# A change to a kernel

A Trainium2 kernel in Tile. Each change is traced through the code before it is run; then its result is given, and at the end why.

## The reference

~~~python
import jax, jax.numpy as jnp
from jax import lax
import numpy as np
D_MODEL = 1024
BATCH = 1
SEQ = 1024
DEPTH = 1
PLE_DIM = 256
D_FF = 2816
HG_HEADS = 8
HG_DK = 128
HG_DV = 128
HG_WIDTH = HG_HEADS * HG_DK
HG_VWIDTH = HG_HEADS * HG_DV
CHUNK = 64
POOL_WINDOWS = (2, 4, 8, 16)
POOL_GROUPS = 4
POOL_CH = 128
POOL_WIDTH = POOL_GROUPS * POOL_CH
IN_SIZES = (HG_WIDTH, HG_WIDTH, HG_VWIDTH, HG_VWIDTH, POOL_WIDTH, D_MODEL, D_MODEL)
IN_COLS = HG_WIDTH * 2 + HG_VWIDTH * 2 + POOL_WIDTH + 2 * D_MODEL
EPS = 1e-6
kernel_name = "hybrid_hgrn2_pool_macaron_block"
def _rmsnorm(x, g):
    xf = x.astype(jnp.float32)
    y = xf * lax.rsqrt(jnp.mean(xf * xf, axis=-1, keepdims=True) + EPS)
    return (y * g.astype(jnp.float32)).astype(x.dtype)
def _swiglu(h, w1, w3, w2):
    return (jax.nn.silu(h @ w1) * (h @ w3)) @ w2
def _hgrn2_chunked(q, k, v, log_f):
    B, S, H, DK = q.shape
    DV = v.shape[-1]
    n_chunks = S // CHUNK
    def to_chunks(t):
        return t.reshape(B, n_chunks, CHUNK, H, t.shape[-1]).transpose(1, 0, 3, 2, 4)
    qc, kc, vc, gc = to_chunks(q), to_chunks(k), to_chunks(v), to_chunks(log_f)
    causal = jnp.tril(jnp.ones((CHUNK, CHUNK), dtype=bool))[:, :, None]
    def step(state, inp):
        qb, kb, vb, gb = inp
        G = jnp.cumsum(gb, axis=2)
        diff = G[:, :, :, None, :] - G[:, :, None, :, :]
        decay = jnp.exp(jnp.where(causal, diff, -jnp.inf))
        scores = jnp.einsum('bhtk,bhsk,bhtsk->bhts', qb, kb, decay)
        o_intra = jnp.einsum('bhts,bhsv->bhtv', scores, vb)
        o_inter = jnp.einsum('bhtk,bhkv->bhtv', qb * jnp.exp(G), state)
        G_last = G[:, :, -1:, :]
        k_dec = kb * jnp.exp(G_last - G)
        new_state = (jnp.exp(G_last[:, :, 0, :])[..., None] * state
                     + jnp.einsum('bhsk,bhsv->bhkv', k_dec, vb))
        return new_state, o_intra + o_inter
    state0 = jnp.zeros((B, H, DK, DV), jnp.float32)
    _, oc = lax.scan(step, state0, (qc, kc, vc, gc))
    return oc.transpose(1, 0, 3, 2, 4).reshape(B, S, H, DV)
def _causal_multiscale_pool(u):
    B, S, G, C = u.shape
    uf = u.astype(jnp.float32)
    cs = jnp.concatenate([jnp.zeros((B, 1, G, C), jnp.float32), jnp.cumsum(uf, axis=1)], axis=1)
    pos = jnp.arange(1, S + 1, dtype=jnp.float32)
    outs = []
    for g, w in enumerate(POOL_WINDOWS):
        csg = cs[:, :, g]
        upper = csg[:, 1:]
        lower = jnp.concatenate([jnp.zeros((B, w - 1, C), jnp.float32), csg[:, :S - w + 1]], axis=1)
        count = jnp.minimum(pos, float(w))[None, :, None]
        outs.append((upper - lower) / count - uf[:, :, g])
    return jnp.stack(outs, axis=2).astype(u.dtype)
def _normal(key, shape, fan_in):
    return jax.random.normal(key, shape, jnp.float32) * (fan_in ** -0.5)
def _gain(key, shape):
    return 1.0 + 0.02 * jax.random.normal(key, shape, jnp.float32)
def setup_inputs(seed: int = 0) -> dict:
    key = jax.random.key(seed)
    ks = jax.random.split(key, 26)
    L = DEPTH
    return {
        "x": jax.random.normal(ks[0], (BATCH, SEQ, D_MODEL), jnp.float32),
        "p": jax.random.normal(ks[1], (DEPTH, BATCH, SEQ, PLE_DIM), jnp.float32),
        "ffn1_norm": _gain(ks[2], (L, D_MODEL)),
        "ffn1_w1": _normal(ks[3], (L, D_MODEL, D_FF), D_MODEL),
        "ffn1_w3": _normal(ks[4], (L, D_MODEL, D_FF), D_MODEL),
        "ffn1_w2": _normal(ks[5], (L, D_FF, D_MODEL), D_FF),
        "mix_norm": _gain(ks[6], (L, D_MODEL)),
        "w_in": _normal(ks[7], (L, D_MODEL, IN_COLS), D_MODEL),
        "hgrn_lb": 0.1 * jax.random.normal(ks[8], (L + 1, HG_WIDTH), jnp.float32),
        "hgrn_onorm": _gain(ks[9], (L, HG_VWIDTH)),
        "w_branch_a": _normal(ks[10], (L, HG_VWIDTH, D_MODEL), HG_VWIDTH),
        "pool_w": _normal(ks[11], (L, POOL_GROUPS, POOL_CH, POOL_CH), POOL_CH),
        "pool_scale": _gain(ks[12], (L, POOL_WIDTH)),
        "w_branch_b": _normal(ks[13], (L, POOL_WIDTH, D_MODEL), POOL_WIDTH),
        "w_out": _normal(ks[14], (L, D_MODEL, D_MODEL), D_MODEL),
        "ffn2_norm": _gain(ks[15], (L, D_MODEL)),
        "ffn2_w1": _normal(ks[16], (L, D_MODEL, D_FF), D_MODEL),
        "ffn2_w3": _normal(ks[17], (L, D_MODEL, D_FF), D_MODEL),
        "ffn2_w2": _normal(ks[18], (L, D_FF, D_MODEL), D_FF),
        "ple_norm": _gain(ks[19], (L, D_MODEL)),
        "ple_w_gate": _normal(ks[20], (L, D_MODEL, D_MODEL), D_MODEL),
        "ple_w_proj": _normal(ks[21], (L, PLE_DIM, D_MODEL), PLE_DIM),
        "ple_post_norm": _gain(ks[22], (L, D_MODEL)),
        "final_norm": _gain(ks[23], (D_MODEL,)),
    }
def reference(x, p, ffn1_norm, ffn1_w1, ffn1_w3, ffn1_w2, mix_norm, w_in, hgrn_lb, hgrn_onorm,
              w_branch_a, pool_w, pool_scale, w_branch_b, w_out, ffn2_norm, ffn2_w1, ffn2_w3,
              ffn2_w2, ple_norm, ple_w_gate, ple_w_proj, ple_post_norm, final_norm):
    B, S, _ = x.shape
    split_points = [int(v) for v in np.cumsum(IN_SIZES)[:-1]]
    lb_all = jnp.cumsum(jax.nn.softmax(hgrn_lb.astype(jnp.float32), axis=0), axis=0)
    for i in range(DEPTH):
        h = _rmsnorm(x, ffn1_norm[i])
        x = x + 0.5 * _swiglu(h, ffn1_w1[i], ffn1_w3[i], ffn1_w2[i])
        h = _rmsnorm(x, mix_norm[i])
        proj = h @ w_in[i]
        q_r, f_r, i_r, og_r, pool_r, ga_r, gb_r = jnp.split(proj, split_points, axis=-1)
        lb = lb_all[i]
        f = lb + (1.0 - lb) * jax.nn.sigmoid(f_r.astype(jnp.float32))
        log_f = jnp.log(f).reshape(B, S, HG_HEADS, HG_DK)
        k = (1.0 - f).reshape(B, S, HG_HEADS, HG_DK)
        q = jax.nn.silu(q_r.astype(jnp.float32)).reshape(B, S, HG_HEADS, HG_DK)
        v = i_r.astype(jnp.float32).reshape(B, S, HG_HEADS, HG_DV)
        o = _hgrn2_chunked(q, k, v, log_f).astype(x.dtype)
        o = _rmsnorm(o, hgrn_onorm[i].reshape(HG_HEADS, HG_DV)) * jax.nn.silu(og_r.reshape(B, S, HG_HEADS, HG_DV))
        y_a = o.reshape(B, S, HG_VWIDTH) @ w_branch_a[i]
        u = pool_r.reshape(B, S, POOL_GROUPS, POOL_CH)
        pooled = _causal_multiscale_pool(u)
        mixed = jnp.einsum('bsgc,gcd->bsgd', pooled, pool_w[i]).reshape(B, S, POOL_WIDTH) * pool_scale[i]
        y_b = mixed @ w_branch_b[i]
        y = jax.nn.sigmoid(ga_r) * y_a + jax.nn.sigmoid(gb_r) * y_b
        x = x + y @ w_out[i]
        h = _rmsnorm(x, ffn2_norm[i])
        x = x + 0.5 * _swiglu(h, ffn2_w1[i], ffn2_w3[i], ffn2_w2[i])
        gate = jax.nn.sigmoid(_rmsnorm(x, ple_norm[i]) @ ple_w_gate[i])
        e = _rmsnorm(p[i] @ ple_w_proj[i], ple_post_norm[i])
        x = x + gate * e
    return _rmsnorm(x, final_norm)
_drawn_inputs = setup_inputs
def setup_inputs(seed=0):
    import zlib
    import numpy as np
    out = dict(_drawn_inputs(seed))
    spreads = {}
    factors = {'ffn1_norm': 6.679,
     'mix_norm': 4.826,
     'hgrn_lb': 8.0,
     'hgrn_onorm': 99.517,
     'pool_scale': 79.926,
     'ffn2_norm': 27.494,
     'ple_norm': 200.0,
     'ple_post_norm': 200.0,
     'final_norm': 24.628}
    for name, (base, spread) in spreads.items():
        noise = np.random.default_rng([zlib.crc32(name.encode()), seed]).standard_normal(out[name].shape)
        drawn = base * np.exp(spread * noise) if base else spread * noise
        out[name] = __import__('jax').numpy.asarray(drawn.astype(out[name].dtype))
    for name, factor in factors.items():
        out[name] = (out[name] * factor).astype(out[name].dtype)
    return out
~~~

## The kernel

This version passes the check below. Parts that the changes do not touch are left out, as marked.

~~~python
from contextlib import ExitStack
import concourse.bass as bass
import concourse.tile as tile
from concourse import mybir
from concourse._compat import with_exitstack
from concourse.masks import make_identity
F32 = mybir.dt.float32
F32R = mybir.dt.float32r
BF16 = mybir.dt.bfloat16
U32 = mybir.dt.uint32
U16 = mybir.dt.uint16
AF = mybir.ActivationFunctionType
ALU = mybir.AluOpType
P = 128
T = 1024
D = 1024
NT = T // P
KC = D // P
FC = 22
FP = FC // 2
HEADS = 8
NG = 4
HALF = 512
# ... lines 24 to 26 left out
ROOM = {"a": (1024, 28), "w": (1024, 12), "q": (1024, 4), "u": (512, 8), "h": (512, 5)}
BANKS = {"pA": 2, "pB": 2, "pC": 1, "aux": 3}
L, R = slice(0, HALF), slice(HALF, 2 * HALF)
@with_exitstack
def hybrid_block(ctx: ExitStack, tc: tile.TileContext, a: dict, out: bass.AP):
    nc = tc.nc
    const = ctx.enter_context(tc.tile_pool(name="const", bufs=1))
# ... lines 34 to 37 left out
    def name(s):
        n_names[0] += 1
        return f"{s}_{n_names[0]}"
    def t_(tag, s, dt=F32):
        n, bufs = ROOM[tag]
        return sb.tile([P, n], dt, tag=tag, name=name(s), bufs=bufs)
    def bank(tag, s=None):
        return psum.tile([P, HALF], F32, tag=tag, name=name(s or tag), bufs=BANKS[tag])
    def small(s, shape, dt=F32):
        return const.tile(list(shape), dt, tag=s, name=s, bufs=1)
    def in_dram(s, n=HALF):
# ... lines 49 to 54 stand in the diff
        nc.gpsimd.tensor_tensor(o, x, y, ALU.add)
    def pool_sub(o, x, y):
        nc.gpsimd.tensor_tensor(o, x, y, ALU.subtract)
    ident = small("ident", [P, P])
    make_identity(nc, ident)
    mhalf = small("mhalf", [P, NT])
    nc.vector.memset(mhalf, -0.5)
    masks = {}
    for h in LEVELS[:5]:
        n = 64 // h
        m = small(f"mask{h}", [P, n], BF16)
        nc.gpsimd.memset(m, 1.0)
        for sign, base in ((1, 0), (-1, h - 1)):
            nc.gpsimd.affine_select(
                out=m, in_=m, pattern=[[-sign * 2 * h, n]],
# ... lines 70 to 87 stand in the diff
        n = src.shape[1]
        hi, lo = t[:, :n], t[:, HALF : HALF + n]
# ... lines 90 to 101 stand in the diff
        nc.tensor.matmul(ps, ah, bl, start=False, stop=False, **kw)
        nc.tensor.matmul(ps, al, bh, start=False, stop=last, **kw)
    def chunks(t, n=4):
        return [t[:, c * P : (c + 1) * P] for c in range(n)]
    stat_n = [0]
    def rstd(rs, ss, n):
        nc.vector.tensor_scalar(rs, ss, 1.0 / n, EPS, ALU.mult, ALU.add)
        nc.gpsimd.tensor_tensor(rs, rs, mhalf[:, : rs.shape[1]], ALU.pow)
    def stat(s, n=1):
# ... lines 111 to 116 stand in the diff
        for c, b in ((L, b11), (R, b21)):
            split(b, tile_[0][:, c], tile_[1][:, c])
# ... lines 119 to 144 stand in the diff
        ps = bank(tag, "tr")
# ... lines 146 to 245 stand in the diff
        def one(c):
            g, c3 = t_("q", "g"), t_("u", "c3")
            g1, g2 = g[:, L], g[:, R]
            def silu(t):
                nc.scalar.activation(t, t, AF.Silu)
            def on12(t):
                silu(t)
                mul(g2, g2, c3)
                chunk.append((g1, g2))
                if len(chunk) == 2:
                    sums(c // 2)
# ... lines 257 to 260 left out
        def sums(p):
            (a11, a21), (a12, a22) = chunk
            chunk.clear()
            s1, s2, s3, s4 = (t_("h", f"gs{i}") for i in range(4))
            pool_add(s1, a21, a22)
            pool_sub(s2, s1, a11)
            pool_sub(s3, a11, a21)
            pool_sub(s4, a12, s2)
            for n_, t in (
                ("A11", a11), ("A12", a12), ("A22", a22),
                ("S1", s1), ("S2", s2), ("S3", s3), ("S4", s4),
            ):
                c = slice((p % 2) * HALF, (p % 2 + 1) * HALF)
                store(gs[n_][p // 2][:, c], t)
        for c in range(FC):
            one(c)
            if after and c in after:
                after[c]()
        flush()
    QUARTERS = ("B11", "B12", "B21", "B22")
    def ffn_down(x_src, w2, gs, first=None):
        x = [None] * NT
# ... lines 283 to 319 stand in the diff
                    7: ((4 + j, R),), 4: ((4 + j, L),),
                }[i]:
                    xs = x[t][:, d]
                    nc.vector.scalar_tensor_tensor(xs, ps, 0.5, xs, ALU.mult, ALU.add)
            tok((1, 2, 6, 5, 3, 7, 4), lhs, rhs, read, {3: lambda: first(x)} if last and first else {})
        return x
    lbr = small("lbr", [P, 2, HEADS])
    load(lbr, a["hgrn_lb"])
    lmax = small("lmax", [P, HEADS])
    nc.vector.tensor_tensor(lmax, lbr[:, 0, :], lbr[:, 1, :], ALU.max)
    for i in range(2):
# ... lines 331 to 337 stand in the diff
    mul(lb, lex[:, 0, :], lsum)
    lb1 = small("lb1", [P, HEADS])
    nc.vector.tensor_scalar(lb1, lb, -1.0, 1.0, ALU.mult, ALU.add)
    e_dram = [in_dram(f"e_dram{t}", D) for t in range(NT)]
    x_dram = [in_dram(f"x_dram{t}", D) for t in range(NT)]
    gs_dram = {n_: [in_dram(f"gs{n_}_{q}", D) for q in range(6)]
               for n_ in ("A11", "A12", "A22", "S1", "S2", "S3", "S4")}
    def two_halves(s, n):
        return [[in_dram(f"{s}{i}_{half}") for half in range(2)] for i in range(n)]
    v_dram, og_dram, o_dram = (two_halves(s, HEADS) for s in ("v_dram", "og_dram", "o_dram"))
    ga_dram, gb_dram, yb_dram, y_dram = (
        two_halves(s, KC) for s in ("ga_dram", "gb_dram", "yb_dram", "y_dram")
    )
    m_dram = two_halves("m_dram", NG)
    warm = sb.tile([P, HALF], BF16, tag="h", name="warm", bufs=ROOM["h"][1])
    nc.vector.memset(warm, 1.0)
# ... lines 354 to 410 stand in the diff
    w_in = a["w_in"]
    scores = [small(f"score{i}", [P, 4, P]) for i in range(2)]
    for s in scores:
        nc.vector.memset(s, 0.0)
    Q, F, V, OG, PU, GA, GB = 0, 8, 16, 24, 32, 36, 44
    heads = {}
    def qf_pair(h):
        qk, f = [t_("q", "qk") for _ in range(2)], [t_("u", "f") for _ in range(2)]
        heads[h] = qk, f
        def q_(half):
            def go(q):
                k = qk[half][:, R]
                nc.scalar.activation(k, q, AF.Sigmoid)
                mul(q, q, k)
            return go
        def f_(half):
            def go(src):
                nc.scalar.activation(f[half], src, AF.Sigmoid)
                nc.vector.tensor_scalar(
                    f[half], f[half], lb1[:, h : h + 1], lb[:, h : h + 1], ALU.mult, ALU.add
                )
            return go
        run_pair(w_in[Q + h], w_in[F + h], act, (qk[0][:, L], qk[1][:, L], f[1]),
                 q_(0), f_(1), f_(0), q_(1))
    def out_pair(wa, wb, act_, done, n=4):
        c1, c2, c3, c4 = (t_("u", "o") for _ in range(4))
        run_pair(
            wa, wb, act_, (c1, c2, c3),
            lambda s: done(0, 0, c1, c1), lambda s: done(1, 1, c3, c3),
            lambda ps: done(1, 0, c4, ps), lambda s: done(0, 1, c2, c2), n=n,
        )
# ... lines 442 to 447 left out
    def og_pair(h):
        def done(i, half, t, src):
# ... lines 450 to 458 left out
    def gate_pair(at, j, dst):
        def done(i, half, t, src):
            nc.scalar.activation(t, src, AF.Sigmoid)
            store(dst[j + i][half], t)
        out_pair(w_in[at + j], w_in[at + j + 1], act, done)
    pw_split = []
    def pool_group(g, u):
        win = 2 << g
        cur, sh = u, 1
        while sh < win:
            nxt = [t_("h", "pw"), t_("h", "pw")]
            for half in range(2):
                c, n = cur[half], nxt[half]
                add(n[:, sh:], c[:, sh:], c[:, :-sh])
                if half == 0:
                    nc.vector.tensor_copy(n[:, :sh], c[:, :sh])
                else:
# ... lines 476 to 485 stand in the diff
            )
        if not pw_split:
            r = t_("h", "pwr")
            load(r.rearrange("p (g d) -> p g d", g=NG), a["pool_w"].rearrange("g c d -> c g d"))
            pw_split.append(hilo_half(r, "w", "pwhl"))
        wh, wl = pw_split[0]
        gc = slice(g * P, (g + 1) * P)
        for half in range(2):
            ph, pl = hilo_half(u[half], "w", "pb")
# ... lines 495 to 498 left out
    def pool_pair(g):
        got = {}
        def done(i, half, t, src):
            if src is not t:
                nc.scalar.copy(t, src)
            got[i, half] = t
            for k in range(2):
                if (k, 0) in got and (k, 1) in got:
                    pool_group(g + k, [got.pop((k, 0)), got.pop((k, 1))])
        out_pair(w_in[PU + g], w_in[PU + g + 1], act, done)
# ... lines 509 to 511 left out
    def hgrn(h, half):
        qk, f = heads[h][0][half], heads[h][1][half]
        q, k = qk[:, L], qk[:, R]
        qc, kc = chunks(q), chunks(k)
# ... lines 516 to 520 left out
        ps = bank("aux")
# ... lines 522 to 527 left out
        ps = bank("aux")
# ... lines 529 to 534 left out
        at = 0
# ... lines 536 to 542 left out
        for hh in LEVELS:
# ... lines 544 to 565 left out
            by = view(tots[hh], 0, [[1, 2], [2, na], [0, hh]])
            mul(both, both, by)
        need = 4 - half
        ps = bank("aux")
# ... lines 570 to 572 left out
        ps = bank("aux")
# ... lines 574 to 576 left out
        for c, (s_, p_) in enumerate(zip(chunks(t_("h", "st")), chunks(ps))):
# ... lines 578 to 582 left out
            else:
                nc.vector.scalar_tensor_tensor(
                    s_, state, tots[128][:, c : c + 1], p_, ALU.mult, ALU.add
# ... lines 586 to 588 left out
        ps = bank("aux")
        for c, p_ in enumerate(chunks(ps)):
            s_ = befores[c]
# ... lines 592 to 598 stand in the diff
        nc.vector.tensor_tensor(
            q.rearrange("p (c t) -> p c t", c=4), ps.rearrange("p (c t) -> p c t", c=4),
            rs.unsqueeze(2).to_broadcast([P, 4, P]), ALU.mult,
        )
        ps = bank("aux")
        for p_, a_ in zip(chunks(ps), qc):
            nc.tensor.transpose(p_, a_, ident)
# ... lines 606 to 767 stand in the diff
        if n_done[t] < 2:
            return
        rs = stat("rs")
        add(rs, ssf[:, t, 0:1], ssf[:, t, 1:2])
        rstd(rs, rs, D)
        for c in (L, R):
            nc.vector.scalar_tensor_tensor(
                x[t][:, c], x[t][:, c], rs[:, 0:1], gf[:, c], ALU.mult, ALU.mult
            )
# ... lines 777 to 792 stand in the diff
    def cols(w):
        k, c = w.shape
        w = w.reshape(k // (2 * P), 2, P, c // P, P)
        return w.transpose(3, 2, 1, 0, 4).reshape(c // P, P, k)
    def quarters(w):
        k = w.shape[0]
        w = w.reshape(k // (4 * P), 2, 2, P, 2, HALF)
        return w.transpose(0, 2, 4, 3, 1, 5).reshape(k // (4 * P), 4, P, 2 * HALF)
    def w2(w):
        w = np.concatenate([w, w[: 2 * P]]).reshape(6 * 4 * P, D)
        return quarters(w)
    r = {
# ... lines 805 to 812 left out
        "w_branch_b": cols(v["w_branch_b"][0]),
        "w_out": quarters(v["w_out"][0]),
        "ple_w_gate": quarters(v["ple_w_gate"][0]),
        "ple_w_proj": v["ple_w_proj"][0],
        "final_norm": v["final_norm"],
    }
    for n in ("ffn1", "ffn2"):
# ... lines 820 to 827 stand in the diff
    import numpy as np
    from concourse.bass_utils import run_bass_kernel_spmd
    arrays = layout(inputs)
    nc = bacc.Bacc("TRN2", target_bir_lowering=False, num_devices=1)
    aps = {
        k: nc.dram_tensor(
            f"in_{k}_dram", x.shape, mybir.dt.from_np(x.dtype), kind="ExternalInput"
# ... lines 835 to 842 left out
~~~

## The check

Each version is built for the chip and then run in the instruction-level simulator with its race detector on. The run must end, and the outputs must be finite and agree with the reference within bounds. A version can fail by a data race, a semaphore race, a deadlock, NaN or inf, wrong values, a read of memory that it has not written, or a refusal by the build. The simulator fills memory that was never written with NaN and refuses most reads of bytes that still belong to an earlier tile. Tile gives a tile its slot at its first write; tiles of one tag take their slots in the order in which the code first writes them, while other ready work may be reordered; a deadlock over slots is found when the kernel is built. The race detector takes semaphore waits and drains, with what follows from them, as order. Queue order serves between TensorE's matmuls and transposes, except in the row-tile case below; on another engine it does not order a compute instruction's write after an earlier compute instruction's read, whatever the distance. It also counts as data races, when nothing orders them, two engines on one PSUM bank and 32-partition quadrant, reads included; two matmuls from different row tiles of one tiling mode into one bank and quadrant; and two Pool instructions in which different Q7 cores both read or both write the same 16 partitions, the cores being counted from each operand's start partition. A wait on an engine's compute instruction covers its earlier compute instructions. Most reads of SBUF or PSUM bytes last written under another tensor's name are refused, padding included.

## Change 1, to the kernel above

~~~diff
--- before.py
+++ after.py
@@ -49,6 +49,8 @@
         return dram.tile([P, n], F32, name=name(s))
     def add(o, x, y):
         nc.vector.tensor_tensor(o, x, y, ALU.add)
+    def sub(o, x, y):
+        nc.vector.tensor_tensor(o, x, y, ALU.subtract)
     def mul(o, x, y):
         nc.vector.tensor_tensor(o, x, y, ALU.mult)
     def pool_add(o, x, y):
@@ -70,18 +72,16 @@
                 compare_op=ALU.is_ge, fill=0.0, base=base, channel_multiplier=sign,
             )
         masks[h] = m
-    invc = small("invc", [P, NG, 16])
-    for g in range(NG):
-        w = 2 << g
-        for t in range(16):
-            nc.gpsimd.memset(invc[:, g, t : t + 1], 1.0 / min(t + 1, w))
+    invc = small("invc", [P, 16])
+    for t in range(16):
+        nc.gpsimd.memset(invc[:, t : t + 1], 1.0 / (t + 1))
     def split(src, hi, lo):
         nc.scalar.copy(hi, src)
         nc.vector.tensor_tensor(lo, src, hi.bitcast(F32), ALU.subtract)
     def hilo(src, tag, s):
         n = src.shape[1]
-        hi, lo = t_(tag, s + "h", F32R), t_(tag, s + "l", F32R)
-        split(src, hi[:, :n], lo[:, :n])
+        hi, lo = t_(tag, s + "h", F32R)[:, :n], t_(tag, s + "l", F32R)[:, :n]
+        split(src, hi, lo)
         return hi, lo
     def hilo_half(src, tag, s):
         t = t_(tag, s, F32R)
@@ -90,12 +90,13 @@
         split(src, hi, lo)
         return hi, lo
     def halves(hl, m=HALF):
-        return [(hl[0][:, c], hl[1][:, c]) for c in (slice(0, m), slice(m, 2 * m))]
+        n = hl[1].shape[1] // m
+        return [(hl[0][:, c], hl[1][:, c]) for c in (slice(i * m, (i + 1) * m) for i in range(n))]
     def load(dst, src):
         nc.sync.dma_start(out=dst, in_=src)
         return dst
     def store(dst, src):
-        nc.sync.dma_start(out=dst, in_=src)
+        nc.scalar.dma_start(out=dst, in_=src)
     def mm3(ps, ah, al, bh, bl, first, last):
         kw = {"skip_group_check": True}
         nc.tensor.matmul(ps, ah, bh, start=first, stop=False, **kw)
@@ -111,6 +112,10 @@
         return const.tile([P, n], F32, tag=f"{s}{n}", name=name(s), bufs=4)
     def gain_rows(ap, tag="w"):
         return load(t_(tag, "gain"), ap.partition_broadcast(P))
+    gains = small("gains", [P, 4, KC])
+    load(gains, a["gains"])
+    ngains = small("ngains", [P, 3, KC])
+    nc.vector.tensor_scalar(ngains, gains[:, :3, :], -1.0, None, ALU.mult)
     NAMES = ("B11", "B21", "B22", "T1", "T2", "T3", "N4")
     def act_first(act, b11, b21):
         tile_ = t_("a", "x0h", F32R), t_("a", "x0l", F32R)
@@ -119,26 +124,26 @@
         one, two = halves(tile_)
         act["B11"].append(one)
         act["B21"].append(two)
-    def act_second(act, b11, b21, b12, b22):
+    def act_second(act, b11, b21, p12, b22, g, ng):
         t1, t3 = t_("w", "t1"), t_("w", "t3")
-        nc.vector.tensor_tensor(t1[:, L], b12, b11, ALU.subtract)
-        nc.vector.scalar_tensor_tensor(t3[:, L], b12, -1.0, b22, ALU.mult, ALU.add)
+        nc.vector.scalar_tensor_tensor(t1[:, L], p12, g, b11, ALU.mult, ALU.subtract)
+        nc.vector.scalar_tensor_tensor(t3[:, L], p12, ng, b22, ALU.mult, ALU.add)
         act["B22"].append(hilo_half(b22, "a", "x3"))
-        pool_sub(t1[:, R], b22, t1[:, L])
-        pool_sub(t3[:, R], b21, t1[:, R])
+        sub(t1[:, R], b22, t1[:, L])
+        sub(t3[:, R], b21, t1[:, R])
         for t, names in ((t1, ("T1", "T2")), (t3, ("T3", "N4"))):
             for n_, hl in zip(names, halves(hilo(t, "a", "x" + names[0]))):
                 act[n_].append(hl)
     def new_act():
         return {n_: [] for n_ in NAMES}
-    def normed_rows(x, g, ts):
+    def normed_rows(x, ts):
         res = []
         for t in ts:
             xn = t_("a", "xn")
             ss, rs = stat("ss"), stat("rs")
             nc.scalar.activation(xn, x[t], AF.Square, accum_out=ss)
             rstd(rs, ss, D)
-            nc.vector.scalar_tensor_tensor(xn, x[t], rs[:, 0:1], g, ALU.mult, ALU.mult)
+            nc.gpsimd.tensor_scalar(xn, x[t], rs[:, 0:1], None, ALU.mult)
             res.append(xn)
         return res
     def turned(xn, kc, tag="aux"):
@@ -146,100 +151,125 @@
         for t in range(4):
             nc.tensor.transpose(ps[:, t * P : (t + 1) * P], xn[t][:, kc * P : (kc + 1) * P], ident)
         return ps
-    def norm_act(x, g, tr="aux"):
+    def norm_act(x, which, tr="aux"):
         act = new_act()
         b1 = {}
+        g = gains[:, which, :]
+        ng = ngains[:, which, :]
         def first():
-            xn = normed_rows(x, g, range(4))
+            xn = normed_rows(x, range(4))
             for kc in range(KC):
                 ps = turned(xn, kc, tr)
                 b1[kc] = t_(("u", "h")[kc >= 6], "b1")
-                nc.scalar.copy(b1[kc], ps)
+                nc.scalar.mul(b1[kc], ps, g[:, kc : kc + 1])
                 if kc % 2:
                     act_first(act, b1[kc - 1], b1[kc])
         def second():
-            xn = normed_rows(x, g, range(4, 8))
+            xn = normed_rows(x, range(4, 8))
             for kc in range(0, KC, 2):
                 p12 = turned(xn, kc)
                 b22 = t_("h", "b22")
-                nc.scalar.copy(b22, turned(xn, kc + 1))
-                act_second(act, b1[kc], b1[kc + 1], p12, b22)
+                nc.scalar.mul(b22, turned(xn, kc + 1), g[:, kc + 1 : kc + 2])
+                act_second(
+                    act, b1[kc], b1[kc + 1], p12, b22, g[:, kc : kc + 1], ng[:, kc : kc + 1]
+                )
         return act, first, second
-    def prep(wa, wb, n):
-        m = n * P
-        one, two = slice(0, m), slice(m, 2 * m)
-        ra, rb, s = (t_("w", x)[:, : 2 * m] for x in ("ra", "rb", "s1"))
-        load(ra, wa)
-        load(rb, wb)
-        w = {}
-        w["A11"], w["A12"] = halves(hilo(ra, "w", "wa"), m)
-        pool_add(s[:, one], rb[:, one], rb[:, two])
-        pool_sub(s[:, two], s[:, one], ra[:, one])
-        w["S1"], w["S2"] = halves(hilo(s, "w", "ws"), m)
-        w["A22"] = hilo_half(rb[:, two], "w", "wd")
-        pool_sub(rb[:, one], ra[:, one], rb[:, one])
-        pool_sub(rb[:, two], ra[:, two], s[:, two])
-        w["S3"], w["S4"] = halves(hilo(rb, "w", "wt"), m)
-        return w
     SIDES = {
         1: ("A11", "B11"), 2: ("A12", "B21"), 3: ("S4", "B22"), 4: ("A22", "N4"),
         5: ("S1", "T1"), 6: ("S2", "T2"), 7: ("S3", "T3"),
     }
-    def up_pair(w, act, c1, c2, c3, n=4):
+    waiting = []
+    def flush():
+        while waiting:
+            waiting.pop(0)()
+    def pair(wa, wb, act, tiles, on11, on22, on21, on12, n=4):
+        m = n * P
+        one, two = slice(0, m), slice(m, 2 * m)
+        c1, c2, c3 = tiles
+        w = {}
+        def parts(src, s):
+            return halves((hilo if n == 4 else hilo_half)(src, "w", s), m)
         def product(i, ps, start):
             s, b = SIDES[i]
             hi, lo = w[s]
             for k in range(n):
                 c = slice(k * P, (k + 1) * P)
                 mm3(ps, hi[:, c], lo[:, c], *act[b][k], start and k == 0, k == n - 1)
-        pa, pb, pc = bank("pA"), bank("pB"), bank("pC")
+        ra, rb = (t_("w", x)[:, : 2 * m] for x in ("ra", "rb"))
+        load(ra, wa)
+        load(rb, wb)
+        w["A11"], w["A12"] = parts(ra, "wa")
+        pa, pc = bank("pA"), bank("pC")
         product(1, pa, True)
         nc.scalar.copy(c1, pa)
         product(2, pc, True)
         add(c1, c1, pc)
-        yield c1
+        on11(c1)
+        yield
+        s = t_("w", "s1")[:, : 2 * m]
+        pool_add(s[:, one], rb[:, one], rb[:, two])
+        pool_sub(s[:, two], s[:, one], ra[:, one])
+        w["S1"], w["S2"] = parts(s, "ws")
+        w["A22"] = hilo_half(rb[:, two], "w", "wd")
+        pool_sub(rb[:, one], ra[:, one], rb[:, one])
+        pool_sub(rb[:, two], ra[:, two], s[:, two])
+        w["S3"], w["S4"] = parts(rb, "wt")
+        yield
+        flush()
+        pb = bank("pB")
         product(6, pa, False)
         nc.scalar.copy(c2, pa)
         product(5, pb, True)
         product(7, pa, False)
         nc.scalar.copy(c3, pa)
         add(c3, c3, pb)
-        yield c3
-        product(4, pa, False)
-        yield pa
-        product(3, pb, False)
-        add(c2, c2, pb)
-        yield c2
-    waiting = []
-    def flush():
-        while waiting:
-            waiting.pop(0)()
-    def run_pair(wa, wb, act, tiles, on11, on22, on21, on12, n=4):
-        w = prep(wa, wb, n)
-        it = up_pair(w, act, *tiles, n=n)
-        on11(next(it))
-        flush()
-        on22(next(it))
+        on22(c3)
         def rest():
-            on21(next(it))
-            on12(next(it))
+            product(4, pa, False)
+            on21(pa)
+            product(3, pb, False)
+            add(c2, c2, pb)
+            on12(c2)
         waiting.append(rest)
+    def steps(it, n=9):
+        for _ in range(n):
+            if next(it, 0) == 0:
+                return
+    starts, held = [], []
+    def run_pair(*args, **kw):
+        it = pair(*args, **kw)
+        if starts:
+            steps(it, 2)
+            starts.pop()()
+            held.append(it)
+            return
+        steps(it, 1)
+        if held:
+            steps(held.pop())
+        steps(it)
     TOK_TAGS = ("pA", "pA", "pB", "pB"), ("pC", "aux", "aux", "aux")
-    def tok(order, lhs, rhs, read, between={}):
+    def tok(order, lhs, rhs, read, between={}, first=()):
         banks = [None] * 4, [None] * 4
-        for i in order:
-            ls, rs = lhs(i), rhs(i)
+        todo = [(i, q) for q in range(2) for i in first]
+        todo += [(i, None) for i in order if i not in first]
+        for i, q in todo:
+            if q is None:
+                ls, rs = ([p for g in f(i, None) for p in g] for f in (lhs, rhs))
+            else:
+                ls, rs = lhs(i, q), rhs(i, q)
             line = int(i in (2, 5, 3))
-            start = i in (1, 2, 5)
+            start = i in (1, 2, 5) and not q
+            last = q in (None, 1)
             for j in range(4):
                 if start:
                     banks[line][j] = bank(TOK_TAGS[line][j])
                 ps = banks[line][j]
                 c = slice(j * P, (j + 1) * P)
                 for k, ((ah, al), (bh, bl)) in enumerate(zip(ls, rs)):
-                    mm3(ps, ah[:, c], al[:, c], bh, bl, start and k == 0, k == len(ls) - 1)
-                read(i, j, ps)
-            if i in between:
+                    mm3(ps, ah[:, c], al[:, c], bh, bl, start and k == 0, last and k == len(ls) - 1)
+                if last:
+                    read(i, j, ps)
+            if last and i in between:
                 between[i]()
     def ffn_up(act, w1, w3, gs, after=None):
         chunk = []
@@ -283,37 +313,47 @@
         for group in ((0, 1), (2, 3), (4, 5)):
             last = group[-1] == 5
             n = [1 if q == 5 else 2 for q in group]
-            raws = [
-                {b: load(t_("a", "r" + b)[:, : m * HALF], w2[q][i][:, : m * HALF])
-                 for i, b in enumerate(QUARTERS)}
-                for q, m in zip(group, n)
-            ]
-            for r, m in zip(raws, n):
-                t3, t2 = t_("w", "t3")[:, : m * HALF], t_("w", "t2")[:, : m * HALF]
-                pool_sub(t3, r["B22"], r["B12"])
-                pool_sub(r["B12"], r["B12"], r["B11"])
-                pool_sub(t2, r["B22"], r["B12"])
-                r["T1"], r["T2"], r["T3"] = r["B12"], t2, t3
-            if x[0] is None:
-                for t in (0, 4, 1, 5, 2, 6, 3, 7):
-                    x[t] = load(t_("a", "x"), x_src[t])
-            def parts(hls, m):
-                return [p for hl, m_ in zip(hls, m) for p in halves(hl)[:m_]]
-            def lhs(i):
+            raws = [{} for _ in group]
+            def raw(k, b):
+                if b not in raws[k]:
+                    c = slice(0, n[k] * HALF)
+                    raws[k][b] = load(
+                        t_("a", "r" + b)[:, c], w2[group[k]][QUARTERS.index(b)][:, c]
+                    )
+                return raws[k][b]
+            def sums(k):
+                r = raws[k]
+                b11, b12, b21, b22 = (raw(k, b) for b in QUARTERS)
+                t2 = t_("w", "t2")[:, : n[k] * HALF]
+                pool_sub(b11, b12, b11)
+                pool_sub(t2, b22, b11)
+                pool_sub(b12, b22, b12)
+                r["T1"], r["T2"], r["T3"] = b11, t2, b12
+            def parts(hls):
+                return [halves(hl)[:m_] for hl, m_ in zip(hls, n)]
+            def lhs(i, _):
                 res = []
                 for q, m in zip(group, n):
                     s = load(t_("a", "gr")[:, : m * HALF], gs[SIDES[i][0]][q][:, : m * HALF])
                     res.append(hilo(s, "a", "g"))
-                return parts(res, n)
-            def rhs(i):
+                return parts(res)
+            def rhs(i, _):
                 b = SIDES[i][1]
                 res = []
-                for r in raws:
+                for k, r in enumerate(raws):
+                    if b == "T2":
+                        sums(k)
                     if b == "N4":
+                        src = r["B21"]
+                    else:
+                        src = r[b] if b in r else raw(k, b)
+                    res.append(hilo(src, "w", "w2"))
+                    if b == "T2":
                         pool_sub(r["B21"], r["B21"], r["T2"])
-                    src = r["B21"] if b == "N4" else r[b]
-                    res.append(hilo(src, "w", "w2"))
-                return parts(res, n)
+                if i in (1, 5) and x[0 if i == 1 else 4] is None:
+                    for t in range(0 if i == 1 else 4, 4 if i == 1 else 8):
+                        x[t] = load(t_("a", "x"), x_src[t])
+                return parts(res)
             def read(i, j, ps):
                 for t, d in {
                     1: ((j, L),), 2: ((j, L),), 6: ((j, R),), 5: ((4 + j, R),), 3: ((j, R),),
@@ -331,7 +371,7 @@
         nc.vector.tensor_tensor(lbr[:, i, :], lbr[:, i, :], lmax, ALU.subtract)
     lex = small("lex", [P, 2, HEADS])
     nc.scalar.activation(lex, lbr, AF.Exp)
-    lsum = small("lsum", [P, HEADS])
+    lsum = lmax
     add(lsum, lex[:, 0, :], lex[:, 1, :])
     nc.vector.reciprocal(lsum, lsum)
     lb = small("lb", [P, HEADS])
@@ -354,57 +394,68 @@
     ps = bank("pA")
     for _ in range(WARM):
         nc.tensor.matmul(ps, warm[:, :P], warm, start=True, stop=True)
-    pw = [[None, None], [None, None]]
     pw_src = (
         a["p"].rearrange("k p t -> p k t"),
         a["ple_w_proj"].rearrange("(k p) d -> p k d", p=P),
     )
-    for i in range(2):
-        for j in (1, 0):
-            r = t_("w", "pw")
-            load(r.rearrange("p (k n) -> p k n", k=2), pw_src[j][:, :, i * HALF : (i + 1) * HALF])
-            pw[j][i] = halves(hilo(r, "w", "pw"))
-    x = [load(t_("a", "x"), a["x"][t * P : (t + 1) * P, :]) for t in range(4)]
-    gain1 = gain_rows(a["ffn1_norm"])
-    x += [load(t_("a", "x"), a["x"][t * P : (t + 1) * P, :]) for t in range(4, NT)]
+    def pw(j, i, tag):
+        r = t_("w", "pw")
+        load(r.rearrange("p (k n) -> p k n", k=2), pw_src[j][:, :, i * HALF : (i + 1) * HALF])
+        return halves(hilo(r, tag, "pw"))
     e_rs = small("e_rs", [P, NT])
     e_ss = small("e_ss", [P, NT, 2])
-    def embed(ts):
-        for t in ts:
+    def embed(half, ps_):
+        for t in range(4 * half, 4 * half + 4):
             c = slice((t % 4) * P, (t % 4 + 1) * P)
             for d in range(2):
                 ps = bank(("pA", "pB")[d])
                 for k in range(2):
-                    (ph, pl), (wh, wl) = pw[0][t // 4][k], pw[1][d][k]
+                    (ph, pl), (wh, wl) = ps_[k], proj[d][k]
                     mm3(ps, ph[:, c], pl[:, c], wh, wl, k == 0, k == 1)
                 e = t_("u", "e")
                 nc.vector.tensor_copy(e, ps)
                 nc.scalar.activation(ps, ps, AF.Square, accum_out=e_ss[:, t, d : d + 1])
                 store(e_dram[t][:, d * HALF : (d + 1) * HALF], e)
-    act, first, second = norm_act(x, gain1)
-    embed(range(4))
+    def norm_embed(d):
+        c = (L, R)[d]
+        gp = load(t_("u", "gp"), a["ple_post_norm"][c].partition_broadcast(P))
+        for t in range(NT):
+            e = load(t_("u", "e"), e_dram[t][:, c])
+            nc.vector.scalar_tensor_tensor(
+                e, e, e_rs[:, t : t + 1], gp, ALU.mult, ALU.mult
+            )
+            store(e_dram[t][:, c], e)
+    p0 = pw(0, 0, "w")
+    proj = [pw(1, d, "q") for d in range(2)]
+    x = [load(t_("a", "x"), a["x"][t * P : (t + 1) * P, :]) for t in range(4)]
+    p1 = pw(0, 1, "w")
+    x += [load(t_("a", "x"), a["x"][t * P : (t + 1) * P, :]) for t in range(4, NT)]
+    act, first, second = norm_act(x, 0)
+    embed(0, p0)
     first()
-    embed(range(4, NT))
-    second()
+    embed(1, p1)
+    starts.append(second)
     add(e_rs, e_ss[:, :, 0], e_ss[:, :, 1])
     rstd(e_rs, e_rs, D)
-    ffn_up(act, a["ffn1_w1"], a["ffn1_w3"], gs_dram)
+    ffn_up(act, a["ffn1_w1"], a["ffn1_w3"], gs_dram,
+           {4: lambda: norm_embed(0), 8: lambda: norm_embed(1)})
     mix = {}
-    def to_next(gain_ap, src, tr="aux"):
+    def to_next(which, tr="aux"):
         def go(x):
-            g = gain_rows(gain_ap)
-            mix["act"], fst, mix["second"] = norm_act(x, g, tr)
+            mix["act"], fst, mix["second"] = norm_act(x, which, tr)
             fst()
             for t in range(4):
                 store(x_dram[t], x[t])
         return go
     def rest_of(x):
-        mix["second"]()
-        for t in range(4, NT):
-            store(x_dram[t], x[t])
+        def second():
+            mix["second"]()
+            for t in range(4, NT):
+                store(x_dram[t], x[t])
+        starts.append(second)
         return mix["act"]
     x = ffn_down([a["x"][t * P : (t + 1) * P, :] for t in range(NT)], a["ffn1_w2"], gs_dram,
-                 to_next(a["mix_norm"], x_dram))
+                 to_next(1))
     act = rest_of(x)
     onorm = load(small("onorm", [P, HEADS]), a["hgrn_onorm"])
     pscale = load(small("pscale", [P, NG]), a["pool_scale"])
@@ -476,10 +527,10 @@
                     add(n[:, :sh], c[:, :sh], cur[0][:, HALF - sh :])
             cur = nxt
             sh *= 2
-        mul(cur[0][:, :16], cur[0][:, :16], invc[:, g, :])
-        nc.vector.tensor_tensor(u[0][:, :16], cur[0][:, :16], u[0][:, :16], ALU.subtract)
+        mul(cur[0][:, :win], cur[0][:, :win], invc[:, :win])
+        sub(u[0][:, :win], cur[0][:, :win], u[0][:, :win])
         for half in range(2):
-            lo = 0 if half else 16
+            lo = 0 if half else win
             nc.vector.scalar_tensor_tensor(
                 u[half][:, lo:], cur[half][:, lo:], 1.0 / win, u[half][:, lo:],
                 ALU.mult, ALU.subtract,
@@ -592,7 +643,7 @@
             nc.tensor.matmul(p_, sc[:, c, :], vc[c], start=True, stop=s_ is None)
             if s_ is not None:
                 nc.tensor.matmul(p_, qc[c], s_, start=False, stop=True)
-        rs = const.tile([P, 4], F32, tag="rso", name=name("rso"), bufs=4)
+        rs = const.tile([P, 4], F32, tag="rso", name=name("rso"), bufs=2)
         for c, (o_, p_) in enumerate(zip(qc, chunks(ps))):
             nc.scalar.activation(o_, p_, AF.Square, accum_out=rs[:, c : c + 1])
         rstd(rs, rs, P)
@@ -606,162 +657,160 @@
         nc.vector.scalar_tensor_tensor(og, ps, onorm[:, h : h + 1], og, ALU.mult, ALU.mult)
         store(o_dram[h][half], og)
     others = [
-        lambda: gate_pair(GB, 0, gb_dram), lambda: gate_pair(GB, 2, gb_dram),
+        lambda: gate_pair(GB, 0, gb_dram), lambda: pool_pair(0),
+        lambda: gate_pair(GB, 2, gb_dram), lambda: pool_pair(2),
         lambda: gate_pair(GB, 4, gb_dram), lambda: gate_pair(GB, 6, gb_dram),
-        lambda: gate_pair(GA, 0, ga_dram), lambda: pool_pair(0),
-        lambda: gate_pair(GA, 2, ga_dram), lambda: pool_pair(2),
+        lambda: gate_pair(GA, 0, ga_dram), lambda: gate_pair(GA, 2, ga_dram),
         lambda: gate_pair(GA, 4, ga_dram), lambda: gate_pair(GA, 6, ga_dram),
     ]
+    qf_pair(0)
     for h in range(HEADS):
-        qf_pair(h)
+        if h < HEADS - 1:
+            qf_pair(h + 1)
         if h % 2 == 0:
             v_pair(h)
             og_pair(h)
-        if h:
-            for half in range(2):
-                hgrn(h - 1, half)
+        for half in range(2):
+            hgrn(h, half)
+        others.pop(0)()
+        if h in (1, 3):
             others.pop(0)()
-    for half in range(2):
-        hgrn(HEADS - 1, half)
-    while others:
-        others.pop(0)()
-    flush()
-    def load_act(src):
-        act_ = new_act()
-        for i in range(len(src) // 2):
-            b1, b2 = t_("w", "b1"), t_("w", "b2")
-            for b, half in ((b1, 0), (b2, 1)):
-                for c, at in ((L, 2 * i), (R, 2 * i + 1)):
-                    load(b[:, c], src[at][half])
-            for n_, hl in zip(("B11", "B21"), halves(hilo(b1, "a", "x0"))):
-                act_[n_].append(hl)
-            act_second(act_, b1[:, L], b1[:, R], b2[:, L], b2[:, R])
-        return act_
-    act = load_act(m_dram)
-    def times(t, src, by):
-        mul(t, src, by)
+    queued = []
+    def in_turn(dst, src):
+        with ExitStack() as turn:
+            if queued:
+                turn.enter_context(tc.issue_after(queued.pop()))
+            queued.append(nc.sync.dma_start(out=dst, in_=src).ins)
+    def load_act(act_, src, i):
+        b1, b2 = t_("q", "b1"), t_("q", "b2")
+        for b, half in ((b1, 0), (b2, 1)):
+            for c, at in ((L, 2 * i), (R, 2 * i + 1)):
+                in_turn(b[:, c], src[at][half])
+        b11, b21, b12, b22 = b1[:, L], b1[:, R], b2[:, L], b2[:, R]
+        def put(names, hl):
+            for n_, p in zip(names, halves(hl)):
+                act_[n_].append(p)
+        put(("B11", "B21"), hilo(b1, "a", "x0"))
+        act_["B22"].append(hilo_half(b22, "a", "x3"))
+        sub(b11, b12, b11)
+        sub(b12, b22, b12)
+        sub(b22, b22, b11)
+        sub(b21, b21, b22)
+        put(("T1", "N4"), hilo(b1, "a", "xT1"))
+        put(("T3", "T2"), hilo(b2, "a", "xT3"))
+    act_b, act_a = new_act(), new_act()
+    for i in range(2):
+        load_act(act_b, m_dram, i)
     for j in range(0, KC, 2):
         gb = [t_("q", "gb") for _ in range(2)]
         for i in range(2):
             for half, c in enumerate((L, R)):
-                load(gb[i][:, c], gb_dram[j + i][half])
+                in_turn(gb[i][:, c], gb_dram[j + i][half])
         def done(i, half, t, src, j=j, gb=gb):
             mul(t, src, gb[i][:, (L, R)[half]])
             store(yb_dram[j + i][half], t)
-        out_pair(a["w_branch_b"][j], a["w_branch_b"][j + 1], act, done, n=2)
-    flush()
-    act = load_act(o_dram)
+        out_pair(a["w_branch_b"][j], a["w_branch_b"][j + 1], act_b, done, n=2)
+        if j < 4:
+            load_act(act_a, o_dram, j // 2)
+    for i in range(2, 4):
+        load_act(act_a, o_dram, i)
     for j in range(0, KC, 2):
         ga = [t_("q", "ga") for _ in range(2)]
         for i in range(2):
             for half, c in enumerate((L, R)):
-                load(ga[i][:, c], ga_dram[j + i][half])
+                in_turn(ga[i][:, c], ga_dram[j + i][half])
         def done(i, half, t, src, j=j, ga=ga):
             yb = load(t_("h", "yb"), yb_dram[j + i][half])
             mul(t, src, ga[i][:, (L, R)[half]])
-            pool_add(t, t, yb)
+            add(t, t, yb)
             store(y_dram[j + i][half], t)
-        out_pair(a["w_branch_a"][j], a["w_branch_a"][j + 1], act, done)
+        out_pair(a["w_branch_a"][j], a["w_branch_a"][j + 1], act_a, done)
     flush()
-    def tok_sides(b, raws):
+    def tok_sides(act_of, w):
         f32 = {}
-        def lhs_src(n_, q):
-            if n_ in ("B11", "B21", "B22"):
-                return b[n_][q]
+        AT = {"A11": 0, "A21": 1, "A12": 2, "A22": 3}
+        def side(n_, q):
             if (n_, q) not in f32:
-                if n_ == "T1":
-                    pool_sub(b["B11"][q], b["B12"][q], b["B11"][q])
-                    f32[n_, q] = b["B11"][q]
+                if n_ in AT:
+                    f32[n_, q] = load(t_("a", "r" + n_), w[q][AT[n_]])
+                elif n_ in ("B11", "B12", "B21", "B22"):
+                    f32[n_, q] = act_of(n_, q)
                 elif n_ == "T2":
-                    f32[n_, q] = t_("w", "t2")
-                    pool_sub(f32[n_, q], b["B22"][q], lhs_src("T1", q))
-                elif n_ == "T3":
-                    lhs_src("T1", q)
-                    pool_sub(b["B12"][q], b["B22"][q], b["B12"][q])
-                    f32[n_, q] = b["B12"][q]
-                else:
-                    pool_sub(b["B21"][q], b["B21"][q], lhs_src("T2", q))
-                    f32[n_, q] = b["B21"][q]
+                    b11, b21, b12, b22 = (side(x, q) for x in ("B11", "B21", "B12", "B22"))
+                    sub(b11, b12, b11)
+                    t2 = t_("w", "t2")
+                    sub(t2, b22, b11)
+                    sub(b12, b22, b12)
+                    f32["T1", q], f32["T2", q], f32["T3", q] = b11, t2, b12
+                elif n_ == "S2":
+                    a11, a12, a21, a22 = (side(x, q) for x in ("A11", "A12", "A21", "A22"))
+                    s2 = t_("w", "s2")
+                    pool_sub(a11, a11, a21)
+                    pool_sub(s2, a22, a11)
+                    pool_add(a21, a21, a22)
+                    f32["S1", q], f32["S2", q], f32["S3", q] = a21, s2, a11
             return f32[n_, q]
-        def rhs_src(n_, q):
-            r = raws[q]
-            if n_ in ("A11", "A12", "A22"):
-                return r[{"A11": "B11", "A12": "B21", "A22": "B22"}[n_]]
-            if (n_, q) not in f32:
-                if n_ == "S1":
-                    f32[n_, q] = t_("w", "s1")
-                    pool_add(f32[n_, q], r["B12"], r["B22"])
-                elif n_ == "S3":
-                    rhs_src("S1", q)
-                    pool_sub(r["B12"], r["B11"], r["B12"])
-                    f32[n_, q] = r["B12"]
-                elif n_ == "S2":
-                    s1 = rhs_src("S1", q)
-                    rhs_src("S3", q)
-                    pool_sub(r["B11"], s1, r["B11"])
-                    f32[n_, q] = r["B11"]
-                else:
-                    pool_sub(r["B21"], r["B21"], rhs_src("S2", q))
-                    f32[n_, q] = r["B21"]
-            return f32[n_, q]
-        def lhs(i):
-            return [p for q in range(2) for p in halves(hilo(lhs_src(SIDES[i][1], q), "a", "y"))]
-        def rhs(i):
-            return [p for q in range(2) for p in halves(hilo(rhs_src(SIDES[i][0], q), "w", "wo"))]
+        def used(n_, q):
+            if n_ == "T2":
+                sub(f32["B21", q], f32["B21", q], f32["T2", q])
+                f32["N4", q] = f32["B21", q]
+            elif n_ == "S2":
+                pool_sub(f32["A12", q], f32["A12", q], f32["S2", q])
+                f32["S4", q] = f32["A12", q]
+        def operand(n_, q, tag, s):
+            if q is None:
+                return [operand(n_, q, tag, s) for q in range(2)]
+            res = halves(hilo(side(n_, q), tag, s))
+            used(n_, q)
+            return res
+        def lhs(i, q):
+            return operand(SIDES[i][1], q, "a", "y")
+        def rhs(i, q):
+            return operand(SIDES[i][0], q, "w", "wo")
         return lhs, rhs
-    def raw_quarters(w):
-        return [{b: load(t_("a", "r" + b), w[q][i]) for i, b in enumerate(QUARTERS)}
-                for q in range(2)]
-    raws = raw_quarters(a["w_out"])
-    b = {n_: [] for n_ in QUARTERS}
-    for q in range(2):
-        for n_, odd, half in (("B11", 0, 0), ("B21", 1, 0), ("B12", 0, 1), ("B22", 1, 1)):
-            t = t_("a", "y")
-            for i, c in enumerate((L, R)):
-                load(t[:, c], y_dram[4 * q + 2 * i + odd][half])
-            b[n_].append(t)
-    x = [load(t_("a", "x"), x_dram[t]) for t in range(NT)]
+    PLACES = {"B11": (0, 0), "B21": (1, 0), "B12": (0, 1), "B22": (1, 1)}
+    def y_of(n_, q):
+        odd, half = PLACES[n_]
+        t = t_("a", "y")
+        for i, c in enumerate((L, R)):
+            load(t[:, c], y_dram[4 * q + 2 * i + odd][half])
+        return t
+    x = [None] * NT
     def read(i, j, ps):
         for t, d in {
             1: ((j, L),), 2: ((j, L),), 6: ((4 + j, L),), 7: ((4 + j, R),), 4: ((j, R),),
             5: ((4 + j, R),), 3: ((4 + j, L),),
         }[i]:
+            if x[t] is None:
+                x[t] = load(t_("a", "x"), x_dram[t])
             add(x[t][:, d], ps, x[t][:, d])
-    tok((1, 2, 6, 7, 4, 5, 3), *tok_sides(b, raws), read,
-        {4: lambda: to_next(a["ffn2_norm"], x_dram, "pA")(x)})
+    tok((1, 2, 6, 7, 4, 5, 3), *tok_sides(y_of, a["w_out"]), read,
+        {4: lambda: to_next(2, "pA")(x)}, first=(1, 2))
     act = rest_of(x)
     ffn_up(act, a["ffn2_w1"], a["ffn2_w3"], gs_dram)
-    b = {n_: [] for n_ in QUARTERS}
-    tail = {}
+    rows = {}
     def turned_rows(x, half):
-        xn = normed_rows(x, tail["g"], range(4 * half, 4 * half + 4))
+        xn = normed_rows(x, range(4 * half, 4 * half + 4))
         names = ("B12", "B22") if half else ("B11", "B21")
         for q in range(2):
             for n_ in names:
-                b[n_].append(t_("a", "b"))
+                rows[n_, q] = t_("a", "b")
             for i, c in enumerate((L, R)):
                 for odd, n_ in enumerate(names):
-                    nc.scalar.copy(b[n_][q][:, c], turned(xn, 4 * q + 2 * i + odd))
-    def first(x):
-        tail["g"] = gain_rows(a["ple_norm"])
-        turned_rows(x, 0)
-    x = ffn_down(x_dram, a["ffn2_w2"], gs_dram, first)
+                    kc = 4 * q + 2 * i + odd
+                    nc.scalar.mul(rows[n_, q][:, c], turned(xn, kc), gains[:, 3, kc : kc + 1])
+    x = ffn_down(x_dram, a["ffn2_w2"], gs_dram, lambda x: turned_rows(x, 0))
     turned_rows(x, 1)
-    raws = raw_quarters(a["ple_w_gate"])
-    gp, gf = gain_rows(a["ple_post_norm"], "q"), gain_rows(a["final_norm"], "q")
+    gf = gain_rows(a["final_norm"], "q")
     ssf = e_ss
     n_done = [0] * NT
-    held = {}
+    kept = {}
     def gate(t, d, src, s):
         c = (L, R)[d]
-        en = t_("q", "en")
-        load(en[:, L], e_dram[t][:, c])
-        nc.vector.scalar_tensor_tensor(
-            en[:, R], en[:, L], e_rs[:, t : t + 1], gp[:, c], ALU.mult, ALU.mult
-        )
+        en = load(t_("h", "en"), e_dram[t][:, c])
         xc = x[t][:, c]
         nc.scalar.activation(s, src, AF.Sigmoid)
-        mul(s, s, en[:, R])
+        mul(s, s, en)
         add(xc, xc, s)
         nc.scalar.activation(s, xc, AF.Square, accum_out=ssf[:, t, d : d + 1])
         n_done[t] += 1
@@ -777,16 +826,16 @@
             store(out[t * P : (t + 1) * P, c], x[t][:, c])
     def read(i, j, ps):
         if i in (1, 6, 5):
-            held[i, j] = t_("u", "g")
-            nc.scalar.copy(held[i, j], ps)
+            kept[i, j] = t_("u", "g")
+            nc.scalar.copy(kept[i, j], ps)
         elif i == 4:
             gate(j, 1, ps, t_("u", "g"))
         else:
             at, t, d = {2: (1, j, 0), 3: (6, 4 + j, 0), 7: (5, 4 + j, 1)}[i]
-            g = held.pop((at, j))
+            g = kept.pop((at, j))
             add(g, g, ps)
             gate(t, d, g, g)
-    tok((1, 2, 6, 5, 7, 3, 4), *tok_sides(b, raws), read)
+    tok((1, 2, 6, 5, 7, 3, 4), *tok_sides(lambda n_, q: rows[n_, q], a["ple_w_gate"]), read)
 def layout(inputs):
     import numpy as np
     v = {k: np.asarray(x) for k, x in inputs.items()}
@@ -820,8 +869,9 @@
         r[f"{n}_w1"] = cols(v[f"{n}_w1"][0])
         r[f"{n}_w3"] = cols(v[f"{n}_w3"][0])
         r[f"{n}_w2"] = w2(v[f"{n}_w2"][0])
-    for n in ("ffn1_norm", "mix_norm", "ffn2_norm", "ple_norm", "ple_post_norm"):
-        r[n] = v[n][0]
+    r["ple_post_norm"] = v["ple_post_norm"][0]
+    norms = [v[n][0] for n in ("ffn1_norm", "mix_norm", "ffn2_norm", "ple_norm")]
+    r["gains"] = np.stack(norms).reshape(4, KC, P).transpose(2, 0, 1)
     return {k: np.ascontiguousarray(x) for k, x in r.items()}
 def kernel(**inputs):
     import concourse.bacc as bacc
~~~

### Trace

1. The diff, in order.
 - `sub` is new (VectorE). `invc` shrinks to [P,16].
 - `hilo` returns slices; `halves` takes its count from the width.
 - `store` moves from the SP queue to the ACT queue.
 - `gains` and `ngains` are new; norm gains move from rows to per-partition scalars. `normed_rows` scales on GpSimd.
 - `prep`/`up_pair` become the generator `pair`. `run_pair` gains `starts`/`held`.
 - `tok` gains `first`. `ffn_down` loads lazily and computes its sums in place.
 - `lsum = lmax`; embed is reordered and `norm_embed` is new; `second` is queued in `starts`.
 - The pool prefix becomes `win` wide; `rso` goes from 4 to 2 buffers.
 - The head loop is reordered: `qf_pair(h + 1)` first, then `hgrn(h, half)`.
 - `load_act` gets chained loads and in-place sums on tag "q"; act_b and act_a overlap.
 - `tok_sides`, the tail and `layout` are rewritten.

2. New operands. `nc.gpsimd.tensor_scalar(xn, x[t], rs[:, 0:1], ...)` has only SBUF operands. `nc.scalar.mul(b1[kc], ps, g[:, kc : kc + 1])` reads PSUM on ScalarE with a [P,1] scale. In `act_second`, `p12` is the only PSUM tensor input of each VectorE instruction. `gains` in `layout` is [4,KC,P] transposed (2,0,1) to [P,4,KC], which matches its tile. All legal.

3. Is `lsum = lmax` safe? lmax is last read by the two subtractions, before `add(lsum, lex..., lex...)`. lex comes from lbr after those. Closed by that order and Tile's tracking of accesses.

4. Prefix of the pool: for win = 2, columns 0 and 1 need 1/1 and 1/2, which `1.0 / (t + 1)` gives; column 2 onward uses 1/win. For win = 16 all 16 are used. Correct.

5. `ffn_down` sums: B11 becomes T1 = B12-B11, t2 = B22-T1, B12 becomes T3 = B22-B12. Is B11 spoiled before product 1 reads it? The order is 1, 2, 6, and `sums` runs at 6, with B21 already split by product 2. N4 = B21-T2 is formed after T2 is split and read at 4, last. The values agree with the earlier ones.

6. `tok_sides`: S3 = A11-A21, S2 = A22-S3, S1 = A21+A22, then S4 = A12-S2. The earlier S2 = S1-A11 = A21+A22-A11 is the same. A12 is consumed by product 2 before 6. With `first=(1, 2)`, the order is (1,q0),(2,q0),(1,q1),(2,q1). Line 0 holds product 1, line 1 product 2; q1 reuses the banks because `start` is false. Consistent.

7. First pair with `starts` filled. `steps(it, 2)` runs product 1 and 2 over B11/B21, then the weight sums; `second` then writes T1..N4. The next pair runs its step 1, finishes the held pair, then itself. Banks: pA has 2, one per open pair; pC has 1, read by `add(c1, c1, pc)` before its reuse; pB is taken after `flush()`. Tag "w": the held pair keeps wah, wal, wsh, wsl, wd, wth, wtl (7), the next adds ra, rb and two splits, 11 of 12, while t1/t3 rotate through. No cycle.

8. act_b and act_a on tag "a". Each `load_act` takes x0 (2), x3 (1), xT1 (2), xT3 (2) = 7. act_b is 14, act_a's first two are 14, total 28 of 28. The last two need act_b's slots while the `rest` of j=6 is still to be emitted. Free by then: x0 and xT3, 8 tiles; i=2 takes 7, i=3 waits on x3 and xT1. Those are released by product(4) and product(3) of that rest, matmuls into banks already held, with no new slot. They are ready work and can run ahead of the blocked loads. Its c4 on "u" comes after branch_a's c1 in first-write order, but the matmuls do not wait for c4. Tag "q" rotates: i=2 takes the two of gb j=4, i=3 takes those of i=2. Closed.

9. The head loop, first trip, h=0. Before the loop `qf_pair(0)` takes the `starts` branch and is held. `qf_pair(1)` finishes it and appends its own `rest`. `v_pair(0)` flushes that and leaves v's rest; `og_pair(0)` flushes v's rest and appends og's own. Then `hgrn(0, 0)` and `hgrn(0, 1)` are emitted. Next `others.pop(0)()` is `gate_pair(GB, 0, ...)`, whose pair calls `flush()`.

10. What does og's pending rest hold? In `out_pair` the four callbacks are `done(0, 0, c1, c1)`, `done(1, 1, c3, c3)`, `done(1, 0, c4, ps)`, `done(0, 1, c2, c2)`. `pair` calls the first two at once; `on21(pa)` and `on12(c2)` sit in `rest`. So og for head 1 half 0 and head 0 half 1 are stored only at the next flush. `hgrn(0, 1)` consumes og of head 0 half 1: `nc.vector.scalar_tensor_tensor(og, ps, onorm[:, h : h + 1], og, ...)`.

11. Is og taken from DRAM earlier in `hgrn`? The load itself and the body of `og_pair` are left out; `og_dram` is allocated per head and half, and no printed line fills `og` otherwise. The old loop ran `hgrn(h - 1)`: head 0 came in trip 1, after `qf_pair(1)` had flushed og's rest. That flush is what the move removed. No printed line flushes between `og_pair(h)` and `hgrn(h, 1)`; `flush()` stands in `pair`, after `ffn_up`, and after branch_a.

12. Does Tile order it? It follows accesses in program order, so a load emitted before the store gets no read-after-write wait on it; the later store waits on the load instead. `og_dram[0][1]` therefore has no writer when it is read. It recurs at h = 2, 4, 6. Odd heads are safe: their half 0 is flushed by the `others` call of the even trip.

13. v for head 0 half 1: its rest is flushed inside `og_pair(0)`, before hgrn. q and f of head h: `qf_pair(h)` is followed by another pair before `hgrn(h)`; for h=7, `v_pair(6)` flushes it. These close.

14. `rso` with 2 buffers: one tile per hgrn call, consumed by the multiply that follows. Fine. `norm_embed` reads `e_dram` after the stores of embed and after `e_rs`; Tile tracks both.

15. Weighing. Slots, banks and algebra close. One fault stands, on every schedule: `hgrn(0, 1)` reads og of head 0 half 1 before the rest of `og_pair(0)` has been emitted, so the bytes were never written. Only a flush in the left-out lines of `og_pair` or `hgrn` would save it. The expected failure is a read of unwritten memory, met before its NaN could reach an output.

Verdict before the run: it reads memory that it has not written, or goes out of bounds (chance of passing: 30 in 100).

### Result

The version produced NaN or inf.

~~~text
NonfiniteError: og_dram0_1_76_203 has 65536 nan elements, 100%
~~~

## Trying a fix

Steps 9 to 12 already found this fault. `og_dram0_1` is head 0, half 1, and 65536 is its whole [128, 512] tile. Before its first reader, a repair must emit the pending rest; flushing after `og_pair(h)` does so for every even head and keeps the new loop order.

~~~diff
--- before.py
+++ after.py
@@ -671,4 +671,5 @@
             v_pair(h)
             og_pair(h)
+            flush()
         for half in range(2):
             hgrn(h, half)
~~~

`flush()` emits `done(1, 0, c4, ps)` and `done(0, 1, c2, c2)` before `hgrn(h, 0)`, so every og tile has its writer before its reader. The rest only uses banks pA and pB that its pair holds, and its c4 on "u" is first written earlier, which lowers the number of open tiles. The last v rest is already flushed inside `og_pair`. What remains is a second fault hidden behind the first, such as a race in the rewritten tail or a changed slot order. Chance of passing: 79 in 100.

The patched version passed the check.

The run confirms that the fault is gone and that this check finds no second fault; the patched version was not run on a chip. The patch cures the fault: `flush()` emits the missing store ahead of its reader. It gives up that the og rest stays pending across both `hgrn` calls of an even trip; only the second of them needed the store first. A `flush()` between the two halves at even h would supply the needed order too. The new loop order stays.

## Why change 1 failed

The rule comes from the code's emission order and Tile's tracking: a dependency follows the order in which accesses are traced, so a load traced first gets no wait on a later store. The earlier kernel deferred the same rest, but ran `hgrn(h - 1, half)` one trip later, after a flush.

On a chip (not run) the load would likewise precede the store, so head 0, half 1, and the same half of heads 2, 4 and 6, would use whatever the DRAM held: harm.

The trace in hindsight. Steps 10 to 12 decided it. The result names the tensor of head 0, half 1, and settles the doubt of step 11, which rested on the left-out load of og.

Step 7 is false: "the held pair keeps wah, wal, wsh, wsl, wd, wth, wtl (7)" and "11 of 12". Products 1 and 2, the last readers of wah and wal, precede the hold, so 5 tiles stay and the next pair's ra, rb and two split tiles make 9.

Step 15 expected "a read of unwritten memory, met before its NaN could reach an output"; the check reported NaN instead, with the same cause. The patched version keeps the slot arrangement of step 8, so its "Closed" holds for the build.

To carry over. When a change moves a consumer earlier, or moves or removes a flush, in a kernel that defers part of a producer through a list such as `waiting`, list what is still pending at the consumer's new place and find the `flush()` that emits its store first.
